# A change to a kernel

A Trainium2 kernel in raw Bass. Each change is traced through the code before it is run; then its result is given, and at the end why.

## The inputs

From the reference program:

~~~python
D_MODEL = 1024
BATCH = 1
SEQ = 2048
DEPTH = 2
D_MIX = D_MODEL
DN_HEADS = 4
DN_HEAD_K = 128
DN_HEAD_V = 128
DN_QK = DN_HEADS * DN_HEAD_K
DN_V = DN_HEADS * DN_HEAD_V
DN_CONV_DIM = 2 * DN_QK + DN_V
CONV_K = 5
DN_CHUNK = 64
N_DIR = 2
ATT_HEADS = 8
ATT_KV_HEADS = 2
ATT_HEAD_DIM = 64
ATT_Q = ATT_HEADS * ATT_HEAD_DIM
ATT_KV = ATT_KV_HEADS * ATT_HEAD_DIM
Q_BLOCK = 128
ROPE_THETA = 10000.0
GRID_W = 64
EPS = 1e-6
IN_SIZES = (DN_CONV_DIM, DN_V, N_DIR * DN_HEADS, N_DIR * DN_HEADS, ATT_Q, ATT_KV, ATT_KV, ATT_Q)
IN_COLS = sum(IN_SIZES)
kernel_name = "hybrid_deltanet_gqa_axial_encoder"
_drawn_inputs = setup_inputs
def setup_inputs(seed: int = 0) -> dict:
    key = jax.random.key(seed)
    ks = jax.random.split(key, 12)
    f32 = jnp.float32
    x = jax.random.normal(ks[0], (BATCH, SEQ, D_MODEL), f32)
    norm_w = 1.0 + 0.02 * jax.random.normal(ks[1], (DEPTH, D_MODEL), f32)
    w_in = jax.random.normal(ks[2], (DEPTH, D_MODEL, IN_COLS), f32) * D_MODEL ** -0.5
    conv_w = jax.random.normal(ks[3], (DEPTH, CONV_K, DN_CONV_DIM), f32) * CONV_K ** -0.5
    a_log = jnp.log(jax.random.uniform(ks[4], (DEPTH, N_DIR, DN_HEADS), f32, 1.0, 16.0))
    dt = jnp.exp(jax.random.uniform(ks[5], (DEPTH, N_DIR, DN_HEADS), f32, np.log(1e-3), np.log(1e-1)))
    dt_bias = dt + jnp.log(-jnp.expm1(-dt))
    dn_norm_w = 1.0 + 0.02 * jax.random.normal(ks[6], (DEPTH, DN_HEAD_V), f32)
    q_norm_w = 1.0 + 0.02 * jax.random.normal(ks[7], (DEPTH, ATT_HEAD_DIM), f32)
    k_norm_w = 1.0 + 0.02 * jax.random.normal(ks[8], (DEPTH, ATT_HEAD_DIM), f32)
    w_out = jax.random.normal(ks[9], (DEPTH, D_MIX, D_MODEL), f32) * D_MIX ** -0.5
    final_norm_w = 1.0 + 0.02 * jax.random.normal(ks[10], (D_MODEL,), f32)
    return {"x": x, "norm_w": norm_w, "w_in": w_in, "conv_w": conv_w, "a_log": a_log,
            "dt_bias": dt_bias, "dn_norm_w": dn_norm_w, "q_norm_w": q_norm_w, "k_norm_w": k_norm_w,
            "w_out": w_out, "final_norm_w": final_norm_w}
def setup_inputs(seed=0):
    import zlib
    import numpy as np
    out = dict(_drawn_inputs(seed))
    spreads = {}
    factors = {'norm_w': 3.069,
     'dn_norm_w': 4.839,
     'q_norm_w': 8.0,
     'k_norm_w': 8.0,
     'final_norm_w': 2.918}
    for name, (base, spread) in spreads.items():
        noise = np.random.default_rng([zlib.crc32(name.encode()), seed]).standard_normal(out[name].shape)
        drawn = base * np.exp(spread * noise) if base else spread * noise
        out[name] = __import__('jax').numpy.asarray(drawn.astype(out[name].dtype))
    for name, factor in factors.items():
        out[name] = (out[name] * factor).astype(out[name].dtype)
    return out
~~~

## The kernel

This version passes the check below. Parts that the changes do not touch are left out, as marked.

~~~python
from contextlib import ExitStack, contextmanager
import numpy as np
import concourse.bass as bass
from concourse import mybir
P = 128
F32 = mybir.dt.float32
F32R = mybir.dt.float32r
ALU = mybir.AluOpType
ACT = mybir.ActivationFunctionType
AX = mybir.AxisListType
SEQ = 2048
D_MODEL = 1024
DEPTH = 2
KT = D_MODEL // P
NC = SEQ // P
QB = 512
NQ = SEQ // QB
HALF = SEQ // 2
CONV_K = 5
PADW = SEQ + CONV_K - 1
EPS = 1e-6
DN_HEADS = 4
N_DIR = 2
ITEMS = N_DIR * DN_HEADS
# ... lines 25 to 27 left out
DH = 64
SCALE = float(DH) ** -0.5
BLK = 32
N_BLK = P // BLK
M_PAST, M_OFF, M_INCL = range(3)
CONV_TILES = 3 * DN_HEADS
T_V, T_Q, T_K = 0, DN_HEADS, 2 * DN_HEADS
T_AQ = CONV_TILES
T_AK = T_AQ + ATT_HEADS // 2
T_AV = T_AK + 1
T_Z = T_AV + 1
N_TILES = T_Z + 8
WCOLS = KT * P + 8
STATS = T_Z - T_Q
QUARTER = P // 4
# ... lines 43 to 48 stand in the diff
FIRST_BESIDE = (0, 2, 5, 8, 10, 12)
def rope_unit(n):
    pair, quarter = n % PAIR_TILES, n // PAIR_TILES
    return pair, quarter * QB
def unit_stores(n):
    return sum(16 * (8 if rope_unit(m)[0] == PAIR_TILES - 1 else 4) for m in range(n % 2, n + 1, 2))
W_BA = 2 * ITEMS
# ... lines 56 to 64 left out
class Buffers:
    def __init__(self, nc, stack, phase):
        self.nc, self.stack, self.phase = nc, stack, phase
    def sbuf(self, name, shape, dtype=F32):
        return self.stack.enter_context(self.nc.sbuf_tensor(f"{self.phase}_sb_{name}", shape, dtype))
    def banks(self):
        return self.stack.enter_context(self.nc.psum_tensor(f"{self.phase}_banks", [P, 8, QB], F32))
# ... lines 72 to 74 left out
def load_input(nc, a, c):
    names = "squared summed stored " + " ".join(f"x_loaded{k}" for k in range(KT))
    with ExitStack() as stack, semaphores(nc, names) as s:
        b = Buffers(nc, stack, "load")
        x = b.sbuf("x", [P, KT, SEQ])
        sq = b.sbuf("sq", [P, 2, SEQ])
        acc = c.sq_acc
        with nc.Block() as block:
# ... lines 83 to 98 left out
            def _(dve):
                nc.vector.memset(acc[:], 0.0).then_inc(s["summed"], 1)
                for k in range(KT):
                    dve.wait_ge(s["squared"], k + 1)
                    dve.wait_ge(s["summed"], k + 1)
                    nc.vector.tensor_tensor(acc[:], acc[:], sq[:, k % 2, :], ALU.add).then_inc(s["summed"], 1)
def diagonals(inv, n):
    return inv[:, n * NC // NQ:(n + 1) * NC // NQ].unsqueeze(2).broadcast_to([P, NC // NQ, P])
def input_projection(nc, a, c, l):
# ... lines 108 to 114 stand in the diff
        h_hi = b.sbuf("h_hi", [P, KT, SEQ], F32R)
        h_lo = b.sbuf("h_lo", [P, KT, SEQ], F32R)
        pad = b.sbuf("pad", [P, 2, PADW])
        out = b.sbuf("out", [P, 2, SEQ])
        w_raw = b.sbuf("w_raw", [P, 2, WCOLS])
# ... lines 120 to 125 stand in the diff
        ba_w = b.sbuf("ba_w", [P, KT, 2 * W_BA], F32R)
        qk_w = b.sbuf("qk_w", [P, 6])
        x_table = b.sbuf("x_table", [P, NC])
        x_inv = b.sbuf("x_inv", [P, NC])
        small = c.sq_acc
        ps = b.banks()
        pads = pad[:].rearrange("p u n -> p (u n)")
        ab = [pads[:, u * 2 * QB:(u + 1) * 2 * QB].rearrange("p (f t) -> p f t", f=2) for u in range(2)]
        xx = [pads[:, (2 + u) * 2 * QB:(3 + u) * 2 * QB].rearrange("p (f t) -> p f t", f=2) for u in range(2)]
# ... lines 135 to 146 stand in the diff
            @block.sync
            def _(sp):
# ... lines 149 to 176 left out
                def load_unit(n):
                    if n >= ROPE_UNITS:
                        return
                    pair, at = rope_unit(n)
# ... lines 181 to 194 left out
                def store_unit(n):
                    pair, at = rope_unit(n)
                    u, cols = n % 2, slice(at, at + QB)
                    for src, low in ((yy[u], 0), (xx[u], DH)):
                        sp.wait_ge(s["lo" if low else "hi"], n + 1)
                        for half in range(2):
                            rows = slice(low + half * QUARTER, low + (half + 1) * QUARTER)
                            if pair < PAIR_TILES - 1:
                                dst = a.att_q[PAIR_HEADS * pair:PAIR_HEADS * (pair + 1), rows, cols]
                                sp.dma_start(dst.rearrange("h r t -> r h t"), src[:, half, :]) \
                                    .then_inc(s[f"rope_stored{u}"], 16)
                            else:
                                for kv in range(KV_HEADS):
                                    sp.dma_start(a.att_k[kv, rows, cols], src[kv:P:PAIR_HEADS, half, :]) \
                                        .then_inc(s[f"rope_stored{u}"], 16)
                t = ROPE_TILE - 2
# ... lines 211 to 221 stand in the diff
                store_tile(ROPE_TILE - 1)
                for t in range(ROPE_TILE, N_TILES):
# ... lines 224 to 233 left out
            def _(pe):
                for t in range(NC):
                    mm = nc.tensor.matmul(ps[:, 4, t:t + 1], c.sq_acc[:, t * P:(t + 1) * P], c.ones[:, 0:1],
# ... lines 237 to 245 left out
                for k in range(KT):
                    pe.wait_ge(s["h_lo"], k + 1)
                    for part, h in enumerate((h_hi, h_lo)):
                        for n in range(NQ):
                            mm = nc.tensor.matmul(ps[0:2 * W_BA, 4 + n, :], ba_w[:, k, :],
# ... lines 251 to 254 left out
                    for w, h in ((w_hi, h_hi), (w_hi, h_lo), (w_lo, h_hi)):
                        for n in range(NQ):
                            mm = nc.tensor.matmul(ps[:, n, :], w[:, 0, k, :], h[:, k, n * QB:(n + 1) * QB],
                                                  start=(k == 0 and w is w_hi and h is h_hi), stop=(k == KT - 1 and w is w_lo))
                mm.then_inc(s["proj_done"], 2)
                def tile_half(i, u, half, sums=()):
                    t = i * 2 + u
                    pe.wait_ge(s["w_hi"], t + 1)
                    pe.wait_ge(s["w_lo"], t + 1)
                    pe.wait_ge(s["psum_free"], 2 * t + half + 1)
                    between = list(sums)
                    for k in range(KT):
                        for w, h in ((w_hi, h_hi), (w_hi, h_lo), (w_lo, h_hi)):
                            if between:
                                for extra in between.pop(0):
                                    extra()
                            for n in range(2):
                                at = half * HALF + n * QB
                                mm = nc.tensor.matmul(
# ... lines 274 to 288 stand in the diff
                    for u in range(2):
# ... lines 290 to 309 stand in the diff
                        for half in range(2):
                            tile_half(i, u, half)
# ... lines 312 to 323 stand in the diff
                nc.scalar.activation(x_table[:], ps[:, 4, 0:NC], ACT.Sqrt, bias=c.eps[:, 0:1],
                                     scale=1.0 / D_MODEL).then_inc(s["x_root"], 1)
                for n in range(NQ):
                    act.wait_ge(s["spread"], n + 1)
                    nc.scalar.copy(scale[:, n * QB:(n + 1) * QB], ps[:, n, :]).then_inc(s["scale_copied"], 1)
                act.wait_ge(s["small_loaded"], 32)
                nc.scalar.copy(ba_w[:, :, 0:W_BA], ba_raw[:]).then_inc(s["ba_hi"], 1)
# ... lines 331 to 348 left out
                act.sem_inc(s["psum_free"], 2)
                with act.Fori(0, CONV_TILES // 2) as i:
                    for u in range(2):
                        t = i * 2 + u
                        split_hi(t + 1, i + u, 1 - u)
                        for half in range(2):
                            lo = CONV_K // 2 + half * HALF
                            act.wait_ge(s["conv_done"], t + 1)
# ... lines 357 to 363 stand in the diff
                    act.wait_ge(s[f"out_stored{u}"], 16 * i + 16)
                    if squares:
                        act.wait_ge(s["squared"], t + 1)
# ... lines 367 to 382 stand in the diff
            @block.vector
            def _(dve):
                dve.wait_ge(s["x_root"], 1)
                nc.vector.reciprocal(x_inv[:], x_table[:]).then_inc(s["x_inv"], 1)
                dve.wait_ge(s["x_inv"], 1)
                for n in range(NQ):
                    nc.vector.tensor_tensor(scale[:, n * QB:(n + 1) * QB].rearrange("p (c t) -> p c t", t=P),
                                            c.ident[:].unsqueeze(1).broadcast_to([P, NC // NQ, P]), diagonals(x_inv, n),
# ... lines 391 to 424 left out
                with dve.Fori(0, CONV_TILES // 2) as i:
                    for u in range(2):
# ... lines 427 to 434 left out
                        for j in range(CONV_K):
# ... lines 436 to 439 left out
                            if j == 0:
                                nc.vector.tensor_scalar(out[:, u, :], src, taps[:, u, j:j + 1], None, ALU.mult).then_inc(done, 1)
                            else:
                                nc.vector.scalar_tensor_tensor(out=out[:, u, :], in0=src, scalar=taps[:, u, j:j + 1],
                                                               in1=out[:, u, :], op0=ALU.mult, op1=ALU.add).then_inc(done, 1)
# ... lines 445 to 467 stand in the diff
                    w_first, w_second, w_negative = 2 * k, 2 * k + 1, 4 + k
                    dve.wait_ge(s[f"ab_loaded{u}"], 16 * (n // 2 + 1))
                    dve.wait_ge(s["rope_loaded"], 16 * (n // PAIR_TILES + 1))
                    if n >= 2:
                        dve.wait_ge(s[f"rope_stored{u}"], unit_stores(n - 2))
                    for dst, half, src, weight, table in ((xx, 0, 0, w_first, 0), (yy, 0, 1, w_negative, 1),
                                                           (xx, 1, 1, w_second, 0), (yy, 1, 0, w_first, 1)):
                        op = nc.vector.scalar_tensor_tensor(out=dst[u][:, half, :], in0=ab[u][:, src, :],
# ... lines 476 to 478 left out
                def rope_rest(n):
# ... lines 480 to 482 left out
                    nc.vector.tensor_tensor(x, x, y, ALU.add).then_inc(s["added"], 1)
# ... lines 484 to 486 left out
                    nc.vector.tensor_tensor(x, x, factor, ALU.mult).then_inc(s["scaled"], 1)
                    dve.wait_ge(s["scaled"], n + 1)
                    nc.vector.tensor_copy(y.bitcast(F32R), x).then_inc(s["hi"], 1)
# ... lines 490 to 501 stand in the diff
                    for n in range(FIRST_BESIDE[t - ROPE_TILE], FIRST_BESIDE[t - ROPE_TILE] + UNITS_BESIDE[t - ROPE_TILE]):
                        rope_products(n)
# ... lines 504 to 515 stand in the diff
    a.dn_part = dram("dn_part", (NC, P, DN_HEADS, P))
    a.dn_o = dram("dn_o", (DN_HEADS, P, SEQ))
    a.att_o = dram("att_o", (ATT_HEADS, DH, SEQ))
# ... lines 519 to 529 stand in the diff
        low = b.sbuf("low", [P, NC, n_ba])
        beta = b.sbuf("beta", [P, NC, ITEMS])
        pos = b.sbuf("pos", [P, NC, ITEMS])
# ... lines 533 to 535 left out
        ln = b.sbuf("ln", [P, NC, ITEMS])
        inv = b.sbuf("inv", [P, NC, ITEMS])
# ... lines 538 to 543 stand in the diff
        vt = b.sbuf("vt", [P, NC, P])
        ps = b.banks()
        with nc.Block() as block:
# ... lines 547 to 552 stand in the diff
                    sp.dma_start(v[kv * DH:(kv + 1) * DH], a.proj[T_AK + kv].rearrange("(r c) t -> r c t", c=PAIR_HEADS)[:, KV_HEADS:]) \
                        .then_inc(s["v_loaded"], 16)
                sp.wait_ge(s["copied"], 1)
                sp.dma_start(a.b_rows.rearrange("c i t -> (c i) t"), rows[:]).then_inc(s["stored"], 16)
                sp.wait_ge(s["stored"], 16)
                sp.wait_ge(s["v_copied"], NQ)
                sp.dma_start(a.att_v.rearrange("p c k d -> p c (k d)"), vt[:]).then_inc(s["v_stored"], 16)
# ... lines 560 to 570 stand in the diff
                        at = (n * NQ + m) * P
# ... lines 572 to 577 stand in the diff
                nc.tensor.matmul(ps[:, 3, 0:NC * ITEMS], c.ones[:], g[:].rearrange("p c i -> p (c i)"),
                                 start=True, stop=True).then_inc(s["summed"], 1)
                pe.wait_ge(s["v_copied"], NQ)
                pe.wait_ge(s["dve_step"], 19)
                nc.tensor.transpose(ps[:, 7, 0:P], c.tok[:, T_BETA].rearrange("p c i -> p (c i)"), c.ident[:]) \
# ... lines 583 to 589 stand in the diff
                act.wait_ge(s["dve_step"], 5)
                nc.scalar.activation(e[:], mag[:], ACT.Exp, scale=-1.0).then_inc(s["act_step"], 1)
                for n in range(NQ):
                    act.wait_ge(s["v_turned"], n + 1)
                    nc.scalar.copy(vt[:, n * NQ:(n + 1) * NQ, :].rearrange("p c d -> p (c d)"), ps[:, NQ + n, :]) \
                        .then_inc(s["v_copied"], 1)
                act.wait_ge(s["dve_step"], 6)
# ... lines 597 to 604 left out
            def _(dve):
                step = s["dve_step"]
                dve.wait_ge(s["ba_turned"], 1)
                parts = ps[:, 0, :].rearrange("p (c w) -> p c w", w=2 * W_BA)
                nc.vector.tensor_copy(low[:], parts[:, :, W_BA:2 * W_BA]).then_inc(step, 1)
                dve.wait_ge(step, 1)
                nc.vector.tensor_tensor(x[:], parts[:, :, 0:W_BA], low[:], ALU.add).then_inc(step, 1)
                dve.wait_ge(step, 2)
                bias = decay[:, 1, :].unsqueeze(1).broadcast_to([P, NC, ITEMS])
                nc.vector.tensor_tensor(u[:], x[:, :, ITEMS:n_ba], bias, ALU.add).then_inc(step, 1)
                dve.wait_ge(step, 3)
# ... lines 616 to 621 stand in the diff
                dve.wait_ge(step, 6)
                nc.vector.scalar_tensor_tensor(out=g[:], in0=u[:], scalar=-1.0, in1=e[:], op0=ALU.add,
                                               op1=ALU.subtract).then_inc(step, 1)
                nc.vector.reciprocal(inv[:], u[:]).then_inc(step, 1)
                dve.wait_ge(step, 8)
                nc.vector.tensor_tensor(g[:], g[:], inv[:], ALU.mult).then_inc(step, 1)
                dve.wait_ge(step, 9)
                dve.wait_ge(s["act_step"], 4)
                nc.vector.tensor_tensor(ln[:], ln[:], g[:], ALU.subtract).then_inc(s["g_copied"], 1)
                dve.wait_ge(s["g_copied"], 1)
                nc.vector.scalar_tensor_tensor(out=ln[:], in0=ln[:], scalar=1.0, in1=pos[:], op0=ALU.mult,
                                               op1=ALU.add).then_inc(step, 1)
                dve.wait_ge(step, 10)
# ... lines 635 to 645 stand in the diff
                dve.wait_ge(step, 16)
                nc.vector.reciprocal(inv[:], beta[:]).then_inc(step, 1)
                dve.wait_ge(step, 17)
                for d in range(N_DIR):
                    h = slice(d * DN_HEADS, (d + 1) * DN_HEADS)
                    nc.vector.tensor_tensor(c.tok[:, T_BETA, :, h], inv[:, :, h], rk2[:].rearrange("p h c -> p c h"),
                                            ALU.mult).then_inc(step, 1)
# ... lines 653 to 659 left out
                nc.vector.tensor_copy(c.tok[:, T_LOG], g[:]).then_inc(s["g_copied"], 1)
                nc.vector.tensor_tensor(pos[:], mag[:], e[:], ALU.subtract).then_inc(s["g_copied"], 1)
                dve.wait_ge(s["turned"], 1)
                nc.vector.tensor_copy(rows[:], ps[:, 7, 0:P]).then_inc(s["copied"], 1)
# ... lines 664 to 667 left out
CHUNK_ORDER = [n // 2 if n % 2 == 0 else NC - 1 - n // 2 for n in range(NC)]
GROUP_STEPS = [(0, 2), (2, 6), (6, 10), (10, 14), (14, 16)]
# ... lines 670 to 689 left out
class Lanes:
# ... lines 691 to 696 left out
    def raw(self, g):
# ... lines 698 to 708 left out
    def column(self, g, n):
        col, wide = BLK - 1 - n, n + 1
# ... lines 711 to 714 left out
def delta_net(nc, a, c, l):
# ... lines 716 to 721 left out
    with ExitStack() as stack, semaphores(nc, names) as s:
        b = Buffers(nc, stack, "dn")
        pair = lambda name: b.sbuf(name, [P, N_DIR, DN_HEADS, P])
        masks = b.sbuf("masks", [P, N_DIR, 3, P])
# ... lines 726 to 737 left out
        r, se, oa, sq, ot, z, o, first_o, btc, y, am, kk = (room[:, n] for n in range(12))
# ... lines 739 to 743 left out
        ps = b.banks()
        bank = lambda n: ps[:, n, :].rearrange("p (h t) -> p h t", h=DN_HEADS)
        mask = lambda side, kind: masks[:, side, kind, :].unsqueeze(1).broadcast_to([P, DN_HEADS, P])
        heads = lambda side: range(side * DN_HEADS, (side + 1) * DN_HEADS)
        inverse, chain, outer, turned = (lambda side: bank(side)), (lambda side: bank(2 + side)), \
            (lambda side: bank(4 + side)), (lambda side: bank(6 + side))
        with nc.Block() as block:
            @block.sync
            def _(sp):
                def load_kqv(n):
                    if n >= 3:
                        sp.wait_ge(s["vt"], n - 2)
                    at = CHUNK_ORDER[n] * P
                    sp.dma_start(kqv[:, n % 3], a.proj[0:3 * DN_HEADS, :, at:at + P].rearrange("f p t -> p f t")) \
                        .then_inc(s[f"kqv_loaded{n % 3}"], 16)
                def store_blocks(n):
                    third = sum(n >= ready for ready in GROUP_READY)
                    sp.wait_ge(s["w"], n + 1)
                    for k in range(N_BLK):
                        at = slice(k * BLK, (k + 1) * BLK)
                        sp.dma_start(a.w_blk[CHUNK_ORDER[n], :, k].rearrange("h s t -> s h t"), w[at, CHUNK_ORDER[n], :, at]) \
                            .then_inc(s[f"w_stored{third}"], 16)
                def load_lanes(g):
                    first, last = GROUP_STEPS[g]
# ... lines 768 to 779 left out
                def load_beta(g):
                    first, last = GROUP_STEPS[g]
# ... lines 782 to 1120 left out
                        nc.gpsimd.tensor_tensor(tmp, factors, row, ALU.mult).then_inc(s["part"], 1)
                        pool.wait_ge(s["part"], done + 1)
                        nc.gpsimd.tensor_tensor(above, above, tmp, ALU.subtract).then_inc(s["part"], 1)
# ... lines 1124 to 1137 left out
                    nc.gpsimd.tensor_tensor(sq[:, side], o[:, side], o[:, side], ALU.mult).then_inc(s["squared"], 1)
# ... lines 1139 to 1197 left out
                        nc.vector.tensor_tensor(tmp, factors, row, ALU.mult).then_inc(s["part"], 1)
                        dve.wait_ge(s["part"], done + 1)
                        nc.vector.tensor_tensor(above, above, tmp, ALU.subtract).then_inc(s["part"], 1)
# ... lines 1201 to 1249 left out
                    nc.vector.tensor_reduce(mean[:, side, :], sq[:, side], AX.X, ALU.add).then_inc(s["summed"], 1)
# ... lines 1251 to 1333 left out
SLOTS = 4
# ... lines 1335 to 1350 left out
        quarter = b.sbuf("quarter", [NQ, NQ, P])
# ... lines 1352 to 1356 left out
        part = b.sbuf("part", [P, NQ, NQ])
        top = b.sbuf("top", [P, NQ])
        o = b.sbuf("o", [DH + 1, 2, QB])
        ps = b.banks()
# ... lines 1361 to 1439 left out
                    nc.tensor.transpose(ps[0:NQ, 6 + slot % 2, 0:P], top[:], c.ident[:]).then_inc(s["turned"], 1)
# ... lines 1441 to 1585 left out
def output_projection(nc, a, c, l):
# ... lines 1587 to 1589 left out
    with ExitStack() as stack, semaphores(nc, names) as s:
# ... lines 1591 to 1596 left out
        more = b.sbuf("x", [P, SEQ])
# ... lines 1598 to 1600 left out
        ps = b.banks()
# ... lines 1602 to 1604 left out
        sq = more[:]
        with nc.Block() as block:
# ... lines 1607 to 1649 left out
            def _(pe):
# ... lines 1651 to 1662 left out
                with pe.Fori(1, KT // 2) as i:
                    for u in range(2):
                        t = i * 2 + u
                        pe.wait_ge(s["w_lo"], t + 1)
                        for half in range(2):
                            pe.wait_ge(s["psum_free"], 2 * t + half + 1)
                            for k in range(KT):
                                for term, (w, y) in enumerate(((w_hi, y_hi[:, k, :]), (w_hi, y_lo[k]), (w_lo, y_hi[:, k, :]))):
                                    for n in range(2):
                                        at = half * HALF + n * QB
                                        mm = nc.tensor.matmul(
# ... lines 1674 to 1746 left out
                        nc.vector.tensor_tensor(acc[:], acc[:], sq, ALU.add).then_inc(s["summed"], 1)
def finish(nc, a, c):
    names = ("const_loaded x_sums x_root x_inv diagonal spread scale_copied normed stored "
             + " ".join(f"x_loaded{k}" for k in range(KT)))
    with ExitStack() as stack, semaphores(nc, names) as s:
# ... lines 1752 to 1757 left out
        ps = b.banks()
        with nc.Block() as block:
# ... lines 1760 to 1766 left out
            def _(pe):
                for t in range(NC):
                    mm = nc.tensor.matmul(ps[:, 4, t:t + 1], c.sq_acc[:, t * P:(t + 1) * P], c.ones[:, 0:1],
# ... lines 1770 to 1791 left out
            def _(act):
                act.wait_ge(s["x_sums"], 1)
                nc.scalar.activation(x_table[:], ps[:, 4, 0:NC], ACT.Sqrt, bias=c.eps[:, 0:1],
                                     scale=1.0 / D_MODEL).then_inc(s["x_root"], 1)
# ... lines 1796 to 1804 left out
FIRST_DIMS = [*range(0, DH // 4), *range(DH // 2, 3 * DH // 4)]
SECOND_DIMS = [d + DH // 4 for d in FIRST_DIMS]
def constants():
    f = np.float32
    i = np.arange(P)
    j, t = i[:, None], i[None, :]
    masks = np.zeros((P, N_DIR, 3, P), f)
    masks[:, 0, M_PAST] = j > t
    masks[:, 1, M_PAST] = j < t
    masks[:, 0, M_OFF] = j // BLK > t // BLK
# ... lines 1815 to 1822 stand in the diff
    ang = np.zeros((P, SEQ), f)
    for p in range(P):
        d = FIRST_DIMS[p // PAIR_HEADS]
        pos = (tok // DH if d < half else tok % DH).astype(f)
        ang[p] = pos * inv[d % (half // 2)]
    cos = np.cos(ang.astype(np.float64)).astype(f)
# ... lines 1829 to 1835 stand in the diff
    dram = lambda n, shape, dt=F32: nc.dram_tensor(n, shape, dt, kind="Internal").ap()
    a.x_res = dram("x_res", (KT, P, SEQ))
    a.ba = dram("ba", (2 * W_BA, SEQ))
    a.proj = dram("proj", (N_TILES, P, SEQ))
    scratch(a, dram)
    with ExitStack() as stack:
        sb = lambda n, shape: stack.enter_context(nc.sbuf_tensor(n, shape, F32))
# ... lines 1843 to 1853 stand in the diff
                @block.sync
# ... lines 1855 to 1865 stand in the diff
            token_inputs(nc, a, c, l)
            delta_net(nc, a, c, l)
            with ExitStack() as inner:
                c.delta = inner.enter_context(nc.sbuf_tensor("ahead_delta", [P, DN_HEADS, SEQ], F32))
                c.gates = inner.enter_context(nc.sbuf_tensor("ahead_gates", [P, DN_HEADS, SEQ], F32R))
                c.w_out = inner.enter_context(nc.sbuf_tensor("ahead_w", [P, 2, KT * P], F32))
                attention(nc, a, c, l)
# ... lines 1873 to 1879 stand in the diff
    w = np.asarray(w_in)
    conv = DN_HEADS * P
# ... lines 1882 to 1908 left out
    for v in (np.asarray(q_norm_w), np.asarray(k_norm_w)):
        first, second = np.repeat(v[:, FIRST_DIMS], PAIR_HEADS, axis=1), np.repeat(v[:, SECOND_DIMS], PAIR_HEADS, axis=1)
# ... lines 1911 to 1931 left out
~~~

## The check

Each version is built for the chip and then run in the instruction-level simulator with its race detector on. The run must end, and the outputs must be finite and agree with the reference within bounds. A version can fail by a data race, a semaphore race, a deadlock, NaN or inf, wrong values, a read of memory that it has not written, or a refusal by the build. The simulator fills memory that was never written with NaN and refuses most reads of bytes that still belong to an earlier tile. The race detector takes semaphore waits and drains, with what follows from them, as order. Queue order serves between TensorE's matmuls and transposes, except in the row-tile case below; on another engine it does not order a compute instruction's write after an earlier compute instruction's read, whatever the distance. It also counts as data races, when nothing orders them, two engines on one PSUM bank and 32-partition quadrant, reads included; two matmuls from different row tiles of one tiling mode into one bank and quadrant; and two Pool instructions in which different Q7 cores both read or both write the same 16 partitions, the cores being counted from each operand's start partition. A wait on an engine's compute instruction covers its earlier compute instructions. Most reads of SBUF or PSUM bytes last written under another tensor's name are refused, padding included.

## Change 1, to the kernel above

~~~diff
--- before.py
+++ after.py
@@ -43,6 +43,8 @@
 PAIR_TILES = 3
 PAIR_HEADS = 4
 N_ROWS = PAIR_HEADS * PAIR_TILES
+ROW_PARTS = 8
+SUM_ROWS = 32
 ROPE_UNITS = PAIR_TILES * NQ
 ROPE_TILE = T_Z + 2
 UNITS_BESIDE = (2, 3, 3, 2, 2, 0)
@@ -108,7 +110,7 @@
     names = ("x_loaded0 x_loaded1 x_loaded2 x_loaded3 x_sums x_root x_inv diagonal spread scale_copied small_loaded normed h_hi h_lo w_loaded0 w_loaded1 w_hi w_lo "
              "proj_done psum_free passed "
              "conv_step taps_kept conv_done out_ready out_stored0 out_stored1 ba_hi ba_split ba_stored edges "
-             "squared stats_done summed root inv_rms turned rows_copied rows_stored qk_w_loaded rope_loaded "
+             "squared squares_high squares_split stats_done rows_copied sums_stored rows_spread root inv_rms rows_stored qk_w_loaded rope_loaded "
              "ab_loaded0 ab_loaded1 inv_loaded0 inv_loaded1 products added scaled hi lo rope_stored0 rope_stored1")
     with ExitStack() as stack, semaphores(nc, names) as s:
         b = Buffers(nc, stack, "proj")
@@ -120,6 +122,8 @@
         w_hi = b.sbuf("w_hi", [P, 2, KT, P], F32R)
         w_lo = b.sbuf("w_lo", [P, 2, KT, P], F32R)
         nw = b.sbuf("nw", [P, KT])
+        with nc.sbuf_tensor("proj_sb_high_squares", [P, SEQ], F32R) as high:
+            pass
         sq = b.sbuf("sq", [P, SEQ])
         taps = b.sbuf("taps", [P, 2, WCOLS - KT * P])
         ba_raw = b.sbuf("ba_raw", [P, KT, W_BA])
@@ -135,12 +139,10 @@
         yy = [sq[:, u * 2 * QB:(u + 1) * 2 * QB].rearrange("p (f t) -> p f t", f=2) for u in range(2)]
         inv = [small[:, u * QB:(u + 1) * QB] for u in range(2)]
         rope = small[:, 2 * QB:4 * QB].rearrange("p (f t) -> p f t", f=2)
-        stats = lambda at, n: small[:, 2 * QB + at:2 * QB + at + n]
-        first_sums = stats(0, PAIR_TILES * NC * 4).rearrange("p (m c r) -> p m c r", m=PAIR_TILES, r=4)
-        rms = stats(PAIR_TILES * NC * 4, PAIR_TILES * NC * 4).rearrange("p (m r c) -> p m r c", m=PAIR_TILES, r=4)
-        rms_flat = stats(PAIR_TILES * NC * 4, PAIR_TILES * NC * 4)
-        row_table = stats(2 * PAIR_TILES * NC * 4, 2 * P).rearrange("p (f t) -> p f t", f=2)
-        sums = ps[:, 4:6, :].rearrange("p b n -> p (b n)")
+        raw, low = small[:], c.low_squares[:]
+        rms = sq[0:N_ROWS * ROW_PARTS, 0:SEQ // ROW_PARTS]
+        sums = ps[0:SUM_ROWS, 4:4 + NQ, :]
+        all_sums = ps[0:N_ROWS + 2 * DN_HEADS, 4:4 + NQ, :].rearrange("p b n -> p (b n)")
         scale = out[:, 1, :]
         xs = [pad[:, 0, 0:SEQ], pad[:, 1, 0:SEQ], out[:, 0, :], sq[:]]
         with nc.Block() as block:
@@ -211,11 +213,13 @@
                 load_weights(t)
                 store_tile(t)
                 load_weights(t + 1)
-                sp.wait_ge(s["rows_copied"], 2)
-                rows_out = a.qk_rows.rearrange("r (c p) -> (r c) p", p=P)
-                sp.dma_start(rows_out[0:P], row_table[:, 0, :]).then_inc(s["rows_stored"], 16)
-                sp.dma_start(rows_out[P:N_ROWS * NC], row_table[0:N_ROWS * NC - P, 1, :]).then_inc(s["rows_stored"], 16)
-                sp.wait_ge(s["rows_stored"], 32)
+                sp.wait_ge(s["rows_copied"], 1)
+                sp.dma_start(rms, small[0:N_ROWS, :].rearrange("r (c t) -> r c t", c=ROW_PARTS)).then_inc(s["rows_spread"], 16)
+                sp.dma_start(a.dn_sums, small[N_ROWS:N_ROWS + 2 * DN_HEADS, :]).then_inc(s["sums_stored"], 16)
+                sp.wait_ge(s["inv_rms"], 1)
+                sp.dma_start(a.qk_rows.rearrange("r (c t) -> (r c) t", c=ROW_PARTS), rms).then_inc(s["rows_stored"], 16)
+                sp.wait_ge(s["rows_stored"], 16)
+                sp.wait_ge(s["sums_stored"], 16)
                 load_rope(0)
                 load_unit(0)
                 load_unit(1)
@@ -274,15 +278,19 @@
                                     ps[:, 2 * half + n, :], w[:, u, k, :], h[:, k, at:at + QB],
                                     start=(k == 0 and w is w_hi and h is h_hi), stop=(k == KT - 1 and w is w_lo))
                     mm.then_inc(s["proj_done"], 1)
-                def square_sum(i, u, n):
+                def square_sum(i, u, n, first=False, last=False):
                     t = i * 2 + u
                     if n == 0:
-                        pe.wait_ge(s["squared"], t + 3)
-                    col = (t - T_Q) * 4 * NC + 4 * n
-                    mm = nc.tensor.matmul(sums[:, bass.ds(col, 4)], sq[:, n * P:(n + 1) * P], c.quarters[:],
-                                          start=True, stop=True)
-                    if n == NC - 1:
+                        pe.wait_ge(s["squares_split"], t + 1)
+                    col = (t - T_Q) * SUM_ROWS
+                    part, quarter = (high, low)[n // NQ], n % NQ
+                    mm = nc.tensor.matmul(sums[:, quarter, :], c.rows[:, col:col + SUM_ROWS],
+                                          part[:, quarter * QB:(quarter + 1) * QB],
+                                          start=first and n < NQ, stop=last and n >= NQ)
+                    if n == 2 * NQ - 1:
                         mm.then_inc(s["stats_done"], 1)
+                def square_sums(i, u, slots, **ends):
+                    return [[]] * slots + [[lambda n=n: square_sum(i, u, n, **ends)] for n in range(2 * NQ)]
                 for half in range(2):
                     tile_half(0, 1, half)
                 with pe.Fori(1, T_Q // 2 + 1) as i:
@@ -290,20 +298,18 @@
                         for half in range(2):
                             tile_half(i, u, half)
                 pe.wait_ge(s["out_ready"], 1)
-                with pe.Fori(T_Q // 2 + 1, T_Z // 2) as i:
+                i = T_Q // 2 + 1
+                for u in range(2):
+                    tile_half(i, u, 0)
+                    tile_half(i, u, 1, square_sums(i - 1, u, 12, first=u == 0))
+                for i in range(T_Q // 2 + 2, T_Z // 2):
                     for u in range(2):
                         tile_half(i, u, 0)
-                        tile_half(i, u, 1, [[lambda n=n: square_sum(i - 1, u, n)] for n in range(NC)])
+                        tile_half(i, u, 1, square_sums(i - 1, u, 12))
                 i = T_Z // 2
-                tile_half(i, 0, 0, [[lambda n=n: square_sum(i - 1, 0, n)] for n in range(NC)])
-                late = [[]] * 12 + [[lambda n=n: square_sum(i - 1, 1, n)] for n in range(8)]
-                late += [[lambda n=n: square_sum(i - 1, 1, n), lambda n=n: square_sum(i - 1, 1, n + 1)] for n in range(8, NC, 2)]
-                tile_half(i, 0, 1, late)
-                tile_half(i, 1, 0)
-                pe.wait_ge(s["inv_rms"], 1)
-                nc.tensor.transpose(ps[:, 6, 0:P], rms_flat[:, 0:P], c.ident[:])
-                nc.tensor.transpose(ps[0:N_ROWS * NC - P, 7, 0:P], rms_flat[:, P:N_ROWS * NC], c.ident[:]) \
-                    .then_inc(s["turned"], 1)
+                tile_half(i, 0, 0)
+                tile_half(i, 0, 1, square_sums(i - 1, 0, 0))
+                tile_half(i, 1, 0, square_sums(i - 1, 1, 8, last=True))
                 tile_half(i, 1, 1)
                 with pe.Fori(T_Z // 2 + 1, N_TILES // 2) as i:
                     for u in range(2):
@@ -312,12 +318,19 @@
             @block.gpsimd
             def _(pool):
                 pool.sem_inc(s["squared"], T_Q + 2)
+                pool.sem_inc(s["squares_high"], T_Q)
+                pool.sem_inc(s["squares_split"], T_Q)
+                pool.sem_inc(s["stats_done"], T_Q)
                 with pool.Fori(T_Q // 2, T_Z // 2) as i:
                     for u in range(2):
                         t = i * 2 + u
                         pool.wait_ge(s["out_ready"], t + 2)
-                        pool.wait_ge(s["stats_done"], t - T_Q)
-                        nc.gpsimd.tensor_tensor(sq[:], out[:, u, :], out[:, u, :], ALU.mult).then_inc(s["squared"], 1)
+                        pool.wait_ge(s["stats_done"], t)
+                        nc.gpsimd.tensor_tensor(high[:], out[:, u, :], out[:, u, :], ALU.mult).then_inc(s["squares_high"], 1)
+                        nc.gpsimd.tensor_tensor(raw, out[:, u, :], out[:, u, :], ALU.mult).then_inc(s["squared"], 1)
+                        pool.wait_ge(s["squares_high"], t + 1)
+                        pool.wait_ge(s["squared"], t + 3)
+                        nc.gpsimd.tensor_tensor(low, raw, high[:].bitcast(F32), ALU.subtract).then_inc(s["squares_split"], 1)
             @block.scalar
             def _(act):
                 act.wait_ge(s["x_sums"], 1)
@@ -357,7 +370,11 @@
                             evacuate(t, u, half, pad[:, u, lo:lo + HALF], ACT.Copy).then_inc(s["psum_free"], 1)
                         act.wait_ge(s["conv_done"], t + 3)
                         nc.scalar.activation(out[:, u, :], out[:, u, :], ACT.Silu).then_inc(s["out_ready"], 1)
-                def plain(i, u, func, more, squares=False):
+                def root_rms():
+                    act.wait_ge(s["rows_spread"], 16)
+                    nc.scalar.activation(rms, rms, ACT.Sqrt, bias=c.eps[0:N_ROWS * ROW_PARTS, 0:1], scale=1.0 / DH) \
+                        .then_inc(s["root"], 1)
+                def plain(i, u, func, more, squares=False, between=None):
                     t = i * 2 + u
                     if more:
                         split_hi(t + 1, i + u, 1 - u)
@@ -367,16 +384,17 @@
                     for half in range(2):
                         e = evacuate(t, u, half, out[:, u, half * HALF:(half + 1) * HALF], func)
                         e.then_inc(s["psum_free"], 1)
+                        if between and half == 0:
+                            between()
                     act.wait_ge(s["psum_free"], 2 * t + 4)
                     act.sem_inc(s["out_ready"], 1)
                 with act.Fori(T_AQ // 2, T_Z // 2) as i:
                     for u in range(2):
                         plain(i, u, ACT.Copy, True, True)
                 plain(T_Z // 2, 0, ACT.Silu, True, True)
-                act.wait_ge(s["summed"], 2)
-                nc.scalar.activation(rms.rearrange("p m r c -> p m c r"), first_sums, ACT.Sqrt, bias=c.eps[:, 0:1],
-                                     scale=1.0 / DH).then_inc(s["root"], 1)
-                plain(T_Z // 2, 1, ACT.Silu, True, True)
+                act.wait_ge(s["stats_done"], T_Z)
+                nc.scalar.copy(small[0:N_ROWS + 2 * DN_HEADS, :], all_sums).then_inc(s["rows_copied"], 1)
+                plain(T_Z // 2, 1, ACT.Silu, True, True, root_rms)
                 for t in range(ROPE_TILE, N_TILES):
                     plain(t // 2, t % 2, ACT.Silu, t + 1 < N_TILES)
                     act.dma_start(a.proj[t], out[:, t % 2, :]).then_inc(s[f"out_stored{t % 2}"], 16)
@@ -445,23 +463,6 @@
                 with dve.Fori(CONV_TILES // 2, T_Z // 2) as i:
                     for u in range(2):
                         split_w(i * 2 + u + 1, 1 - u)
-                def inverse_rms():
-                    att_sums = sums[:, (T_AQ - T_Q) * 4 * NC:STATS * 4 * NC] \
-                        .rearrange("p (m f c r) -> p m f c r", m=PAIR_TILES, f=2, r=4)
-                    dve.wait_ge(s["stats_done"], STATS)
-                    nc.vector.tensor_copy(first_sums, att_sums[:, :, 0]).then_inc(s["summed"], 1)
-                    dve.wait_ge(s["summed"], 1)
-                    nc.vector.tensor_tensor(first_sums, att_sums[:, :, 1], first_sums, ALU.add).then_inc(s["summed"], 1)
-                    nc.vector.tensor_reduce(c.sums[:].rearrange("p t c -> p (t c)"),
-                                            sums[:, 0:2 * DN_HEADS * 4 * NC].rearrange("p (n r) -> p n r", r=4),
-                                            AX.X, ALU.add).then_inc(s["edges"], 1)
-                    dve.wait_ge(s["root"], 1)
-                    nc.vector.reciprocal(rms_flat, rms_flat).then_inc(s["inv_rms"], 1)
-                def copy_rows():
-                    dve.wait_ge(s["turned"], 1)
-                    nc.vector.tensor_copy(row_table[:, 0, :], ps[:, 6, 0:P]).then_inc(s["rows_copied"], 1)
-                    nc.vector.tensor_copy(row_table[0:N_ROWS * NC - P, 1, :], ps[0:N_ROWS * NC - P, 7, 0:P]) \
-                        .then_inc(s["rows_copied"], 1)
                 def rope_products(n):
                     pair = rope_unit(n)[0]
                     u, k = n % 2, int(pair == PAIR_TILES - 1)
@@ -490,12 +491,12 @@
                     dve.wait_ge(s["hi"], n + 1)
                     nc.vector.tensor_tensor(x.bitcast(F32R), x, y, ALU.subtract).then_inc(s["lo"], 1)
                 split_w(T_Z + 1, 1)
-                inverse_rms()
                 split_w(T_Z + 2, 0)
-                copy_rows()
+                dve.wait_ge(s["root"], 1)
+                nc.vector.reciprocal(rms, rms).then_inc(s["inv_rms"], 1)
                 dve.wait_ge(s["qk_w_loaded"], 16)
                 nc.vector.tensor_scalar(qk_w[:, 4:6], qk_w[:, 1:4:2], -1.0, None, ALU.mult).then_inc(s["edges"], 1)
-                dve.wait_ge(s["edges"], 4)
+                dve.wait_ge(s["edges"], 3)
                 for t in range(ROPE_TILE, N_TILES):
                     if t + 1 < N_TILES:
                         split_w(t + 1, (t + 1) % 2)
@@ -504,12 +505,14 @@
                         rope_rest(n)
 TABLES = 5
 T_LOG, T_BETA, T_END, T_CHUNK, T_NEG_EG = range(TABLES)
+SUMS_AT = 256
 DN_D = P
 def scratch(a, dram):
     a.b_rows = dram("b_rows", (NC, ITEMS, P))
     a.w_blk = dram("w_blk", (NC, DN_HEADS, N_BLK, BLK, BLK))
     a.d_blk = dram("d_blk", (2, NC, N_DIR, DN_HEADS, N_BLK, BLK, BLK))
     a.qk_rows = dram("qk_rows", (N_ROWS, SEQ))
+    a.dn_sums = dram("dn_sums", (2 * DN_HEADS, SEQ))
     a.att_q = dram("att_q", (ATT_HEADS, P, SEQ))
     a.att_k = dram("att_k", (KV_HEADS, P, SEQ))
     a.att_v = dram("att_v", (P, NC, KV_HEADS, DH))
@@ -519,11 +522,12 @@
     a.att_den = dram("att_den", (ATT_HEADS, SEQ))
     a.den_rows = dram("den_rows", (ATT_HEADS, SEQ))
 def token_inputs(nc, a, c, l):
-    names = "loaded ba_turned act_step dve_step summed g_copied turned copied stored v_loaded v_turned v_copied v_stored"
+    names = "loaded ba_turned sums_turned sums_copied act_step dve_step summed g_copied turned copied stored v_loaded v_turned v_copied v_stored"
     n_ba = 2 * ITEMS
     with ExitStack() as stack, semaphores(nc, names) as s:
         b = Buffers(nc, stack, "tab")
         ba = b.sbuf("ba", [2 * W_BA, SEQ])
+        square_sums = b.sbuf("square_sums", [2 * DN_HEADS, SEQ])
         masks = b.sbuf("masks", [P, N_DIR, P])
         decay = b.sbuf("decay", [P, 2, ITEMS])
         x = b.sbuf("x", [P, NC, n_ba])
@@ -538,6 +542,7 @@
         g = b.sbuf("g", [P, NC, ITEMS])
         rate = b.sbuf("rate", [P, ITEMS])
         kk = b.sbuf("kk", [P, DN_HEADS, NC])
+        token_sums = b.sbuf("token_sums", [P, 2 * DN_HEADS, NC])
         rk2 = b.sbuf("rk2", [P, DN_HEADS, NC])
         rows = b.sbuf("rows", [P, P])
         v = b.sbuf("v", [P, SEQ])
@@ -547,6 +552,7 @@
             @block.sync
             def _(sp):
                 sp.dma_start(ba[:], a.ba).then_inc(s["loaded"], 16)
+                sp.dma_start(square_sums[:], a.dn_sums).then_inc(s["loaded"], 16)
                 sp.dma_start(masks[:], a.masks[:, :, M_INCL, :]).then_inc(s["loaded"], 16)
                 sp.dma_start(decay[:], a.decay[l].partition_broadcast(P)).then_inc(s["loaded"], 16)
                 for kv in range(KV_HEADS):
@@ -560,11 +566,15 @@
                 sp.wait_ge(s["v_stored"], 16)
             @block.tensor
             def _(pe):
-                pe.wait_ge(s["loaded"], 48)
+                pe.wait_ge(s["loaded"], 64)
                 for n in range(NC):
                     mm = nc.tensor.transpose(ps[:, 0, n * 2 * W_BA:(n + 1) * 2 * W_BA], ba[:, n * P:(n + 1) * P],
                                              c.ident[0:2 * W_BA, 0:2 * W_BA])
                 mm.then_inc(s["ba_turned"], 1)
+                for n in range(NC):
+                    mm = nc.tensor.transpose(ps[:, 2, SUMS_AT + n * 2 * DN_HEADS:SUMS_AT + (n + 1) * 2 * DN_HEADS],
+                                             square_sums[:, n * P:(n + 1) * P], c.ident[0:2 * DN_HEADS, 0:2 * DN_HEADS])
+                mm.then_inc(s["sums_turned"], 1)
                 pe.wait_ge(s["v_loaded"], 32)
                 for n in range(NQ):
                     for m in range(NQ):
@@ -572,6 +582,7 @@
                         mm = nc.tensor.transpose(ps[:, NQ + n, m * P:(m + 1) * P], v[:, at:at + P], c.ident[:])
                     mm.then_inc(s["v_turned"], 1)
                 pe.wait_ge(s["dve_step"], 11)
+                pe.wait_ge(s["sums_copied"], 1)
                 for d in range(N_DIR):
                     h = slice(d * DN_HEADS, (d + 1) * DN_HEADS)
                     nc.tensor.matmul(ps[:, 1 + d, 0:NC * DN_HEADS], masks[:, d, :], g[:, :, h], start=True, stop=True)
@@ -583,7 +594,7 @@
                     .then_inc(s["turned"], 1)
             @block.scalar
             def _(act):
-                act.wait_ge(s["loaded"], 48)
+                act.wait_ge(s["loaded"], 64)
                 nc.scalar.activation(rate[:], decay[:, 0, :], ACT.Exp).then_inc(s["act_step"], 1)
                 act.wait_ge(s["dve_step"], 2)
                 nc.scalar.activation(beta[:], x[:, :, 0:ITEMS], ACT.Exp, scale=-1.0).then_inc(s["act_step"], 1)
@@ -616,6 +627,9 @@
                 nc.vector.tensor_scalar(pos[:], u[:], 0.0, None, ALU.max).then_inc(step, 1)
                 nc.vector.scalar_tensor_tensor(out=mag[:], in0=u[:], scalar=-1.0, in1=u[:], op0=ALU.mult,
                                                op1=ALU.max).then_inc(step, 1)
+                dve.wait_ge(s["sums_turned"], 1)
+                nc.vector.tensor_copy(token_sums[:], ps[:, 2, SUMS_AT:SUMS_AT + 2 * DN_HEADS * NC]
+                                      .rearrange("p (c f) -> p f c", f=2 * DN_HEADS)).then_inc(s["sums_copied"], 1)
                 dve.wait_ge(s["act_step"], 3)
                 dve.wait_ge(step, 5)
                 nc.vector.tensor_scalar(u[:], e[:], 1.0, None, ALU.add).then_inc(step, 1)
@@ -635,11 +649,11 @@
                 nc.vector.scalar_tensor_tensor(out=g[:], in0=ln[:], scalar=-1.0,
                                                in1=rate[:].unsqueeze(1).broadcast_to([P, NC, ITEMS]),
                                                op0=ALU.mult, op1=ALU.mult).then_inc(step, 1)
-                k0 = T_K - T_Q
-                nc.vector.tensor_scalar(kk[:], c.sums[:, k0:k0 + DN_HEADS, :], EPS, None, ALU.add).then_inc(step, 1)
+                dve.wait_ge(s["sums_copied"], 1)
+                nc.vector.tensor_scalar(kk[:], token_sums[:, DN_HEADS:2 * DN_HEADS, :], EPS, None, ALU.add).then_inc(step, 1)
                 dve.wait_ge(step, 12)
                 nc.vector.reciprocal(rk2[:], kk[:]).then_inc(step, 1)
-                nc.vector.tensor_scalar(c.q_eps[:], c.sums[:, 0:DN_HEADS, :], EPS, None, ALU.add).then_inc(step, 1)
+                nc.vector.tensor_scalar(c.q_eps[:], token_sums[:, 0:DN_HEADS, :], EPS, None, ALU.add).then_inc(step, 1)
                 dve.wait_ge(step, 14)
                 nc.vector.tensor_scalar(c.q_eps[:], c.q_eps[:], EPS * DN_D, None, ALU.mult).then_inc(step, 1)
                 nc.vector.tensor_scalar(beta[:], beta[:], 1.0, None, ALU.add).then_inc(step, 1)
@@ -1815,8 +1829,11 @@
     masks[:, 1, M_OFF] = j // BLK < t // BLK
     masks[:, 0, M_INCL] = j <= t
     masks[:, 1, M_INCL] = j >= t
-    ind = np.zeros((P, 4), f)
-    ind[i, i % PAIR_HEADS] = 1
+    rows = np.zeros((P, STATS, SUM_ROWS), f)
+    for tile in range(2 * DN_HEADS):
+        rows[:, tile, N_ROWS + tile] = 1
+    for tile in range(2 * DN_HEADS, STATS):
+        rows[i, tile, PAIR_HEADS * ((tile - 2 * DN_HEADS) // 2) + i % PAIR_HEADS] = 1
     half = DH // 2
     inv = (f(10000.0) ** (-np.arange(0, half, 2, dtype=f) / f(half))).astype(f)
     tok = np.arange(SEQ)
@@ -1829,7 +1846,7 @@
     sin = np.sin(ang.astype(np.float64)).astype(f)
     quarter = np.zeros((NQ, NQ, 1), f)
     quarter[np.arange(NQ), np.arange(NQ)] = -1
-    return {"masks": masks, "ident": np.eye(P, dtype=f), "ones": np.ones((P, P), f), "quarters": ind,
+    return {"masks": masks, "ident": np.eye(P, dtype=f), "ones": np.ones((P, P), f), "rows": rows.reshape(P, STATS * SUM_ROWS),
             "rope": np.stack([cos, sin]), "quarter": np.ascontiguousarray(np.broadcast_to(quarter, (NQ, NQ, P)))}
 def build(nc, a):
     c = Arrays()
@@ -1843,11 +1860,12 @@
         c.ident = sb("c_ident", [P, P])
         c.ones = sb("c_ones", [P, P])
         c.eps = sb("c_eps", [P, 2])
-        c.quarters = sb("c_quarters", [P, 4])
-        c.sums = sb("c_sums", [P, 2 * DN_HEADS, NC])
+        c.rows = stack.enter_context(nc.sbuf_tensor("c_rows", [P, STATS * SUM_ROWS], F32R))
         c.tok = sb("c_tok", [P, TABLES, NC, ITEMS])
         c.v_scale = sb("c_v_scale", [P, NC, DN_HEADS])
         c.q_eps = sb("c_q_eps", [P, DN_HEADS, NC])
+        with nc.sbuf_tensor("c_low_squares", [P, SEQ], F32R) as c.low_squares:
+            pass
         c.sq_acc = sb("c_sq_acc", [P, SEQ])
         with semaphores(nc, "loaded set_up") as s:
             with nc.Block() as block:
@@ -1855,11 +1873,13 @@
                 def _(sp):
                     sp.dma_start(c.ident[:], a.ident).then_inc(s["loaded"], 16)
                     sp.dma_start(c.ones[:], a.ones).then_inc(s["loaded"], 16)
-                    sp.dma_start(c.quarters[:], a.quarters).then_inc(s["loaded"], 16)
+                    sp.dma_start(c.sq_acc[:, 0:STATS * SUM_ROWS], a.rows).then_inc(s["loaded"], 16)
                     sp.wait_ge(s["loaded"], 48)
                 @block.vector
                 def _(dve):
                     nc.vector.memset(c.eps[:], EPS).then_inc(s["set_up"], 1)
+                    dve.wait_ge(s["loaded"], 48)
+                    nc.vector.tensor_copy(c.rows[:], c.sq_acc[:, 0:STATS * SUM_ROWS]).then_inc(s["set_up"], 1)
         load_input(nc, a, c)
         with nc.Fori(0, DEPTH) as l:
             input_projection(nc, a, c, l)
@@ -1873,7 +1893,7 @@
                 output_projection(nc, a, c, l)
         finish(nc, a, c)
 _SHAPES = ["x_in", "w_in", "w_ba", "norm_w", "decay", "dn_norm_w", "qk_norm_w", "w_out",
-           "masks", "ident", "ones", "quarters", "rope", "quarter"]
+           "masks", "ident", "ones", "rows", "rope", "quarter"]
 def lay_out(x, norm_w, w_in, conv_w, a_log, dt_bias, dn_norm_w, q_norm_w, k_norm_w, w_out, final_norm_w):
     depth = w_in.shape[0]
     g = {"x_in": np.asarray(x)[0].T.reshape(KT, P, SEQ)}
~~~

### Trace

1. Hunks in order.
- Constants `ROW_PARTS = 8`, `SUM_ROWS = 32`.
- Semaphores: `squares_high`, `squares_split`, `sums_stored`, `rows_spread` added; `summed`, `turned` dropped.
- `high` [128, 2048] F32R, allocated and freed at once, just before `sq`.
- `raw = small[:]` (that is `c.sq_acc`), `low = c.low_squares[:]`, `rms = sq[0:96, 0:256]`, `sums = ps[0:32, 4:8, :]`, `all_sums = ps[0:20, 4:8]`.
- SP: SBUF-to-SBUF DMA `small` to `rms`, store to `a.dn_sums`, store of `rms` to `a.qk_rows`.
- PE: `square_sum` becomes 8 accumulating matmuls per tile into banks 4 to 7; the loop is unrolled; the transposes go.
- Pool: three `tensor_tensor` per tile, writing `high`, `raw`, `low`.
- ACT: copy of `all_sums` into `small`; `root_rms` between two halves.
- DVE: `inverse_rms` and `copy_rows` removed; reciprocal in place on `rms`; `edges` wait 4 to 3.
- `token_inputs`: load of `a.dn_sums`, transposes into bank 2 at column 256, `token_sums`, `loaded` 48 to 64.
- Constants: `rows` replaces `quarters`; `c.rows` F32R; `c.low_squares` allocated and freed just before `c.sq_acc`; `c.rows` staged through `c.sq_acc`.

2. Numbers. DN_HEADS = 4, so T_Q = 4, CONV_TILES = 12, T_AQ = 12. `ATT_HEADS // 2` = 4 gives T_AK = 16, T_AV = 17, T_Z = 18, STATS = 14, N_ROWS = 12. `rms` has 12·8 = 96 partitions and 2048/8 = 256 columns. `c.rows` has 14·32 = 448 columns.

3. Storage. `high` is freed by `pass` and `sq`, of the same 8 KiB per partition, is allocated next; `c.low_squares` and `c.sq_acc` stand in the same relation. The pairs are evidently meant to share bytes; the allocator's code is not printed. If they share, then `high` and `sq` are two names for one range, and `low` and `raw` are two names for another.

4. Setup block. The DVE copy into `c.rows` waits `loaded` ≥ 48, which needs all three DMAs. That closes the read of `c.sq_acc[:, 0:448]`.

5. Pool loop counts. Presets: `squared` = 6, `squares_high` = `squares_split` = `stats_done` = 4. Trip t = 4: `stats_done` ≥ 4 passes. The two products raise `squares_high` to 5 and `squared` to 7. The waits ask for t+1 = 5 and t+3 = 7, so both are met by this trip. The subtraction raises `squares_split` to 5, which PE asks for with t+1. Trip t = 5 waits `stats_done` ≥ 5, raised by the eighth matmul of tile 4. That matmul follows the `squares_split` wait, so the rewrite of `high` and `raw` comes after the reads by Pool and PE. Last trip t = 17: `stats_done` ≥ 17, then PE ends at 4+14 = 18 = T_Z, the value ACT waits for. The counts agree.

6. Two new Pool neighbours. Both lines stand with no wait between them:
`nc.gpsimd.tensor_tensor(high[:], out[:, u, :], out[:, u, :], ALU.mult)`
`nc.gpsimd.tensor_tensor(raw, out[:, u, :], out[:, u, :], ALU.mult)`
Both read `out[:, u, :]`. Do different Q7 cores read the same 16 partitions? Every operand starts at partition 0, so core k serves partitions 16k to 16k+15 in both. The outputs are disjoint. This suspicion closes on the start partitions.

7. Names on Pool and PE reads. Pool reads `high[:].bitcast(F32)`, written under `high`, and `raw`, written under `c_sq_acc`. It writes `low` under `c_low_squares` over the same bytes, element for element in one instruction. PE reads `high` and `low` under the names that wrote them. On the next trip `raw` is written before it is read.

8. Names afterwards. ACT writes `small[0:20, :]` under `c_sq_acc`; the two DMAs read rows 0:12 and 12:20 after `rows_copied` ≥ 1. `rms` is written under `sq` by the spread DMA before ACT reads it, behind `rows_spread` ≥ 16. The printed rope lines write `yy` before reading it. The fills of `inv` and `rope`, and the reset of `acc` in `output_projection`, are left out.

9. Does `out[:, u]` get rewritten while Pool reads it? ACT's `plain` waits `squared` ≥ t+1. For t = 12 that is 13, reached when trip 10's second product completes (value t+3). A wait on it covers the first product, and the subtraction does not read `out`. Ordered.

10. PSUM banks 4 to 7. First group: i = 3, tile t = (3−1)·2 = 4, `first` true, `start` for n = 0 to 3, one matmul per bank, all on quadrant 0. All later matmuls add onto set bits. The projection uses banks 0 to 3, so its `start` flags do not touch these. `square_sums(…, 12)` has 20 slots, within the 8·3 = 24 pops. Earlier readers of banks 4 to 7 precede by `pe.wait_ge(s["out_ready"], 1)` as far as printed; the `ba` evacuation lines are left out. ACT's copy waits `stats_done` ≥ 18, and no later matmul in this phase writes those banks.

11. Deadlock at the tail? PE in tile 19 half 0 waits `squares_split` ≥ 18. Pool trip 17 needs `out_ready` ≥ 19 and `stats_done` ≥ 17, the latter given in tile 18 half 1. ACT evacuates tile 18, copies, evacuates half 0 of tile 19, then waits `rows_spread`. SP issues that DMA after `rows_copied`, after `store_tile(18)` and `load_weights(19)`. DVE's `split_w(T_Z + 2, 0)` now precedes the `root` wait; ACT's `split_hi` for tile 20 precedes `root_rms`. No cycle appears in the printed lines.

12. The spread DMA. Source `small[0:12, :]` viewed as [12, 8, 256]; its later dims stay within a partition. Destination `rms` is [96, 256]. The element count is 24576 on both sides and the order is (r, c, t), matching the later `(r c) t` store. The shapes differ in rank; whether `dma_start` accepts this, the Trainium skill does not say. Its write to `sq` follows PE's last read of `high` through `stats_done` 18 and `rows_copied`. `load_rope(0)` waits `rows_stored` and `sums_stored`; the first implies `rows_spread` through `root` and `inv_rms`.

13. Removed DVE block. The `tensor_reduce` gave one `edges` increment, hence 4 to 3. The `stats_done` wait moves to ACT. DVE's later writes to `yy` follow loads issued after `rows_stored`.

14. `token_inputs`. Four DMAs give 64. Transposes write bank 2, columns 256 to 383, fp32, from 8 partitions. DVE's copy waits `sums_turned`; the matmul into bank 2 waits `sums_copied`, which separates the engines on that bank. `kk` reads `token_sums` after `sums_copied` ≥ 1. The `step` counts are unchanged.

15. Values. Rows 12 to 19 hold full-tile sums for tiles 4 to 11: q in 0:4, k in 4:8, as `kk` and `c.q_eps` index them. Tiles 12 to 17 map to row 4·pair + i%4, summing both tiles of a pair as before. `high + low` restores the square.

16. Legality and space. Pool writes F32R into SBUF only; the Trainium skill does not say whether GpSimd may round to F32R. The F32R matmul has M = 32, N = 512. Growth is 1792 bytes for `c.rows` less 528 removed; if the pairs share bytes, nothing else grows.

17. Weighing. No printed line gives a certain fault. The open risks, in order of meeting, are a build refusal (Pool F32R output, use of freed tensors, the rank-mismatched DMA), then a read under the wrong name in omitted lines. The riskiest new access is Pool's rewrite of `high` and `raw` under PE's reads, closed by `pool.wait_ge(s["stats_done"], t)`. The forecast is a pass.

Verdict before the run: it passes the check (chance of passing: 57 in 100).

### Result

The version passed the check. It also gave the right result on a Trainium2 chip.

## Why change 1 passed

A near version failed with a data race:

~~~text
PsumBankConflict: PSUM bank conflict (core 0): PE WRITE(tab_banks) and the earlier DVE READ(tab_banks) both use PSUM bank 2, partitions 0-31, and nothing orders them: the earlier instruction is DVE instruction #245 and engine PE is only synchronized with DVE instructions through #244.
[cut]
~~~

From that version to this one (the hunks that bear on the fault; 2 others are left out):

~~~diff
--- before.py
+++ after.py
@@ -582,4 +583,5 @@
                     mm.then_inc(s["v_turned"], 1)
                 pe.wait_ge(s["dve_step"], 11)
+                pe.wait_ge(s["sums_copied"], 1)
                 for d in range(N_DIR):
                     h = slice(d * DN_HEADS, (d + 1) * DN_HEADS)
@@ -626,4 +628,7 @@
                 nc.vector.scalar_tensor_tensor(out=mag[:], in0=u[:], scalar=-1.0, in1=u[:], op0=ALU.mult,
                                                op1=ALU.max).then_inc(step, 1)
+                dve.wait_ge(s["sums_turned"], 1)
+                nc.vector.tensor_copy(token_sums[:], ps[:, 2, SUMS_AT:SUMS_AT + 2 * DN_HEADS * NC]
+                                      .rearrange("p (c f) -> p f c", f=2 * DN_HEADS)).then_inc(s["sums_copied"], 1)
                 dve.wait_ge(s["act_step"], 3)
                 dve.wait_ge(step, 5)
@@ -645,10 +650,9 @@
                                                in1=rate[:].unsqueeze(1).broadcast_to([P, NC, ITEMS]),
                                                op0=ALU.mult, op1=ALU.mult).then_inc(step, 1)
-                token_sums = ps[:, 2, SUMS_AT:SUMS_AT + 2 * DN_HEADS * NC].rearrange("p (c f) -> p f c", f=2 * DN_HEADS)
-                dve.wait_ge(s["sums_turned"], 1)
-                nc.vector.tensor_scalar(kk[:], token_sums[:, DN_HEADS:2 * DN_HEADS], EPS, None, ALU.add).then_inc(step, 1)
+                dve.wait_ge(s["sums_copied"], 1)
+                nc.vector.tensor_scalar(kk[:], token_sums[:, DN_HEADS:2 * DN_HEADS, :], EPS, None, ALU.add).then_inc(step, 1)
                 dve.wait_ge(step, 12)
                 nc.vector.reciprocal(rk2[:], kk[:]).then_inc(step, 1)
-                nc.vector.tensor_scalar(c.q_eps[:], token_sums[:, 0:DN_HEADS], EPS, None, ALU.add).then_inc(step, 1)
+                nc.vector.tensor_scalar(c.q_eps[:], token_sums[:, 0:DN_HEADS, :], EPS, None, ALU.add).then_inc(step, 1)
                 dve.wait_ge(step, 14)
                 nc.vector.tensor_scalar(c.q_eps[:], c.q_eps[:], EPS * DN_D, None, ALU.mult).then_inc(step, 1)
~~~

The tightest place is PSUM bank 2 in `token_inputs`. The new transposes put the sums in columns 256 to 383, and the matmul into `ps[:, 1 + d, 0:NC * DN_HEADS]` writes columns 0 to 63 of that bank at d = 1. The deciding rule comes from the Trainium skill, PSUM — Partial Sum Buffer: two engines on one bank and quadrant collide even at different addresses. The message agrees.

In the near version, `kk` and `c.q_eps` read the sums straight from bank 2. The matmul waited only `pe.wait_ge(s["dve_step"], 11)`. Increment 11 comes from the write of `g`, increment 12 from `kk`. The message says PE is synchronized through #244 and the read is #245, so these are likely the `g` write and the `kk` read.

This version reads the sums from bank 2 once, with `nc.vector.tensor_copy(token_sums[:], ps[:, 2, ...])`, between increments 5 and 6, and `kk` and `c.q_eps` read SBUF. `pe.wait_ge(s["sums_copied"], 1)` orders the matmul after the copy. By the check's rule that a wait on an engine's compute instruction covers its earlier compute instructions, the wait for 11 already does so; the version without the added wait is not run. Moving the read is what closes the conflict.

The trace in hindsight. Step 14 decided it: it found both users of bank 2 and the `sums_copied` wait, though it missed that `dve_step` ≥ 11 also covers the copy.

Step 16 is false in "nothing else grows": `token_inputs` gains `square_sums`, 8192 bytes per partition, and `token_sums`, 512 bytes.

Step 3 guessed that the freed tensors share bytes with the next allocation. Steps 8 and 10 rested on left-out lines. Step 9 tested only the `plain` tiles; the waits before DVE rewrites `out` in the convolution tiles are left out.

The build and the chip run settle the open doubts: Pool's F32R output, the freed tensors and the DMA between shapes of different rank were accepted and gave the right result.

To carry over. When a change parks new data in spare columns of a PSUM bank that TensorE writes again later, list every VectorE or ScalarE read of what the bank held before that write. Count semaphore increments to check that the later matmul's wait lies at or after the last such read, since disjoint columns give no protection.
